# A change to a kernel

A Trainium2 kernel in raw Bass. Each change is traced through the code before it is run; then its result is given, and at the end why.

## The inputs

From the reference program:

~~~python
D_MODEL = 1024
BATCH = 1
SEQ = 512
DEPTH = 1
CHUNK = 64
QUERY_BLOCK = 2 * CHUNK
SB_HEADS = 8
SB_HEAD_DIM = 64
SB_WIDTH = SB_HEADS * SB_HEAD_DIM
CONV_GROUPS = 8
CONV_WIDTH = D_MODEL // 2
CONV_K = 3
N_BRANCHES = 2
IN_WIDTH = 3 * SB_WIDTH + 3 * CONV_WIDTH + N_BRANCHES * D_MODEL
PEER_HEADS = 8
PEER_QUERY_DIM = 256
PEER_HALF = PEER_QUERY_DIM // 2
N_KEYS = 128
N_EXPERTS = N_KEYS * N_KEYS
PEER_TOPK = 16
PEER_TOKEN_BLOCK = 128
RMS_EPS = 1e-6
kernel_name = 'hybrid_stickbreak_shortconv_peer'
_drawn_inputs = setup_inputs
def setup_inputs(seed: int = 0) -> dict:
    key = jax.random.key(seed)
    ks = jax.random.split(key, 16)
    f32 = jnp.float32
    nrm = lambda k, shape, s: jax.random.normal(k, shape, f32) * s
    return {
        'x': nrm(ks[0], (BATCH, SEQ, D_MODEL), 1.0),
        'norm_mix': 1.0 + nrm(ks[1], (DEPTH, D_MODEL), 0.02),
        'w_in': nrm(ks[2], (DEPTH, D_MODEL, IN_WIDTH), D_MODEL ** -0.5),
        'conv_w': nrm(ks[3], (DEPTH, CONV_K, 1, CONV_WIDTH), CONV_K ** -0.5),
        'conv_b': nrm(ks[4], (DEPTH, CONV_WIDTH), 0.01),
        'w_branch_a': nrm(ks[5], (DEPTH, SB_WIDTH, D_MODEL), SB_WIDTH ** -0.5),
        'w_branch_b': nrm(ks[6], (DEPTH, CONV_WIDTH, D_MODEL), CONV_WIDTH ** -0.5),
        'w_out': nrm(ks[7], (DEPTH, D_MODEL, D_MODEL), D_MODEL ** -0.5),
        'norm_ffn': 1.0 + nrm(ks[8], (DEPTH, D_MODEL), 0.02),
        'w_q': nrm(ks[9], (DEPTH, D_MODEL, PEER_HEADS * PEER_QUERY_DIM), D_MODEL ** -0.5),
        'sub_keys': nrm(ks[10], (DEPTH, PEER_HEADS, 2, N_KEYS, PEER_HALF), PEER_HALF ** -0.5),
        'expert_u': nrm(ks[11], (DEPTH, N_EXPERTS, D_MODEL), D_MODEL ** -0.5),
        'expert_v': nrm(ks[12], (DEPTH, N_EXPERTS, D_MODEL), PEER_HEADS ** -0.5),
        'final_norm': 1.0 + nrm(ks[13], (D_MODEL,), 0.02),
    }
def setup_inputs(seed=0):
    import zlib
    import numpy as np
    out = dict(_drawn_inputs(seed))
    spreads = {}
    factors = {'conv_b': 4.98, 'final_norm': 7.535, 'norm_ffn': 2.675}
    for name, (base, spread) in spreads.items():
        noise = np.random.default_rng([zlib.crc32(name.encode()), seed]).standard_normal(out[name].shape)
        drawn = base * np.exp(spread * noise) if base else spread * noise
        out[name] = __import__('jax').numpy.asarray(drawn.astype(out[name].dtype))
    for name, factor in factors.items():
        out[name] = (out[name] * factor).astype(out[name].dtype)
    return out
~~~

## The kernel

This version passes the check below. Parts that the changes do not touch are left out, as marked.

~~~python
from contextlib import ExitStack
import numpy as np
import concourse.bass as bass
from concourse import mybir
F = mybir.dt.float32
R = mybir.dt.float32r
U32 = mybir.dt.uint32
ALU = mybir.AluOpType
ACT = mybir.ActivationFunctionType
X = mybir.AxisListType.X
ds = bass.ds
P = 128
T = 512
D = 1024
NB = T // P
C = D // P
SBW = 512
CW = 512
HEADS = 8
PAIRS = HEADS // 2
HD = 64
CT = CW // P
KEYS = 128
LISTS = 16
TOPK = 16
EPS = 1e-6
# ... lines 27 to 29 left out
PRIMED = 1
# ... lines 31 to 45 left out
    def put(self, name, kb, shape, dt=F):
        return self.nc.alloc_sbuf_tensor_at(name, shape, dt, offset=self.base + int(kb * KB))
def mix_program(nc, sem, psum, m, a, acc, sT, const, u_raw, u_in, u_view, score, rank, gain, st):
    ident, iota, tri, ones, causal, gap, vecs = (const[k] for k in (
        "ident", "iota", "tri", "ones", "causal", "gap", "vecs"))
    xh, xl = sT
# ... lines 52 to 57 left out
    xn = m.put("xn", 84, [P, NB, D])
# ... lines 59 to 68 left out
    v = m.put("v", 178, [P, NB, P])
# ... lines 70 to 72 left out
    cy = m.put("cy", 187, [P, T])
    ga = m.put("ga", 189, [P, T])
    gb = m.put("gb", 191, [P, T])
    ot = [m.put(f"ot{i}", 193 + 2 * i, [P, T]) for i in range(2)]
    keyT = m.put("keyT", 152, [P, LISTS, KEYS])
    key = m.put("key", 160, [P, LISTS, P])
    rows = m.put("rows", 197, [32, P])
# ... lines 80 to 85 stand in the diff
    var, rs, tmp = (st[:, i, :] for i in range(2, 5))
    pj = psum[0:3]
    zt = psum[3:6]
    av = psum[6]
    tp = psum[7]
    S = {n: sem(n) for n in (
        "rows_in key_in sq_done var_ready root_ready xn_ready vec_T vec_in xT_full xT_hi xT_lo "
        "vT_full v_ready z_full z_copied abs_done soft_done sp_ready sp_hi sp_lo t_full "
        "t_used arg_ready att_ready av_full av_hi av_lo cv_y cv_hi cv_lo "
        "mg_sum mg_hi mg_lo oT_full x_added sum_consts xn_more scales "
        "key_T key_ready s_full s_out gain_in consts vchain vmax conv wcol made raw_b").split()}
# ... lines 97 to 101 left out
    x_in = [sem(f"x_in{b}") for b in range(NB)]
    nb_ring = [psum[3], psum[5], psum[6], psum[7]]
# ... lines 104 to 106 left out
    w_a = a["w_branch_a"][0].rearrange("(c p) f -> p c f", p=P)
    w_b = a["w_branch_b"][0].rearrange("(c p) f -> p c f", p=P)
    L4 = 16
    with nc.Block() as block:
        @block.sync
        def _(sp_):
            for free in (*w_lo, *(S[n] for n in ("t_used", "av_lo", "x_added", "s_out", "oT_full", "s_full"))):
# ... lines 114 to 127 stand in the diff
            with sp_.Fori(0, PAIRS) as p:
                for slot, f0 in enumerate((Q0, K0, V0)):
                    load(slot, p * 2, w_in[:, :, ds(p * P + f0, P)])
                for slot, f0 in enumerate((CB0, CC0, CU0)):
                    load(slot, p * 2 + 1, w_in[:, :, ds(p * P + f0, P)])
            with sp_.Fori(0, C) as c:
                load(0, c + 8, w_in[:, :, ds(c * P + GA0, P)])
                load(1, c + 8, w_in[:, :, ds(c * P + GB0, P)])
                load(2, c + 8, w_a[:, :, ds(c * P, P)])
                sp_.dma_start(raw[2][:, 4:8, :], w_b[:, :, ds(c * P, P)]).then_inc(S["raw_b"], 16)
            sp_.wait_ge(S["av_hi"], PAIRS)
            sp_.dma_start(key[:], a["sub_keys"][0].rearrange("h q k c -> k (h q) c")).then_inc(S["key_in"], 16)
            with sp_.Fori(0, C // 2) as i:
                for slot in range(2):
                    load(slot, i + L4, w_o[:, :, ds(i * 2 * P + slot * P, P)])
            with sp_.Fori(0, LISTS // 2) as i:
                for slot in range(2):
                    load(slot, i + (L4 + C // 2), w_q[:, :, ds(i * 2 * P + slot * P, P)])
            sp_.wait_ge(S["x_added"], C + PRIMED)
            for i in range(2):
                sp_.dma_start(u_raw[i][:].unsqueeze(1), u_view[:, i:i + 1, :]).then_inc(u_in[i], 16)
        @block.gpsimd
        def _(pool):
# ... lines 151 to 162 left out
            last.then_inc(S["consts"], 1)
            pool.wait_ge(S["consts"], 1)
# ... lines 165 to 173 left out
            with pool.Fori(0, C) as c:
                for slot in range(3):
                    split(slot, c + (PAIRS + CT))
            with pool.Fori(L4, L4 + 12) as r:
# ... lines 178 to 180 left out
        def _(pe):
            def chunk(out, slot, hi, lo, i, at, first, last):
                for n, (w, x) in enumerate(((wh, hi), (wh, lo), (wl, hi))):
                    done = nc.tensor.matmul(out, w[slot][:, at, :], x[:, i, :],
                                            start=(first and n == 0), stop=(last and n == 2))
                return done
            def three_pass(out, slot, hi, lo, chunks, w0=0):
                for i in range(chunks):
                    last = chunk(out, slot, hi, lo, i, w0 + i, i == 0, i == chunks - 1)
                return last
            def project(slot, r, hi, lo):
# ... lines 192 to 215 stand in the diff
                if e == 0:
                    pe.wait_ge(S["t_used"], p * 2 + PRIMED)
                else:
                    pe.wait_ge(S["z_copied"], p * 2 + 1)
                h = slice(e * HD, (e + 1) * HD)
                for kb, o in ROW.items():
# ... lines 222 to 224 left out
            def sums(p, e):
# ... lines 226 to 228 left out
                for kb, o in ROW.items():
                    for jb in range(kb, NB):
                        for half in (sph, spl):
# ... lines 232 to 236 left out
            def outputs(p):
                pe.wait_ge(S["av_lo"], p + PRIMED)
                pe.wait_ge(S["v_ready"], p + 1)
                for e in range(2):
                    h = slice(e * HD, (e + 1) * HD)
                    pe.wait_ge(S["att_ready"], p * 2 + e + 1)
                    for kb in range(NB):
                        last = nc.tensor.matmul(av[h, kb * P:], v[:, kb, h], z[:, e, ROW[kb]:ROW[kb] + T - kb * P],
                                                start=(kb == 0), stop=(kb == NB - 1))
                last.then_inc(S["av_full"], 1)
            def transpose_v(p):
                pe.wait_ge(taken[2], p * 2 + 1)
                for b in range(NB):
                    last = nc.tensor.transpose(tp[:, b * P:(b + 1) * P], vT[:, b * P:(b + 1) * P], ident[:])
                last.then_inc(S["vT_full"], 1)
            pe.wait_ge(S["consts"], 1)
# ... lines 253 to 259 stand in the diff
                    sums(before, 0)
                project(1, r, xh, xl)
                if before is not None:
                    sums(before, 1)
                project(2, r, xh, xl)
                if before is not None:
                    outputs(before)
                scores(p, 0)
                project(0, r + 1, xh, xl)
                transpose_v(p)
                scores(p, 1)
                project(1, r + 1, xh, xl)
                project(2, r + 1, xh, xl)
            pair(0, 0)
            pe.wait_ge(S["sum_consts"], 1)
            with pe.Fori(1, PAIRS) as p:
                pair(p, p * 2, before=p - 1)
            def gated(r, before=None):
# ... lines 278 to 285 left out
                pe.wait_ge(S["cv_lo"], CT)
# ... lines 287 to 297 left out
            def transpose_out(slot, i):
                pe.wait_ge(taken[slot], i + (L4 + 1))
                pe.wait_ge(S["x_added"], i * 2 + slot + PRIMED)
# ... lines 301 to 326 left out
            def score_list(slot, i):
                pe.wait_ge(taken[slot], i + (L4 + C // 2 + 1))
                pe.wait_ge(S["s_out"], i * 2 + PRIMED)
                at = slice(i * 2 + slot, i * 2 + slot + 1) if isinstance(i, int) else ds(i * 2 + slot, 1)
                for b in range(NB):
                    last = nc.tensor.matmul(zt[slot][:, b * P:(b + 1) * P], ot[slot][:, b * P:(b + 1) * P],
# ... lines 333 to 339 stand in the diff
                project(0, i + (L5 + 1), xh, xl)
                score_list(1, i)
            project(1, L5 + LISTS // 2 - 1, xh, xl)
            score_list(0, LISTS // 2 - 1)
# ... lines 344 to 359 stand in the diff
                    nc.scalar.activation(xh[:, c, :], nb_ring[c % 4][:], ACT.Copy,
                                         scale=vecs[:, gain + c:gain + c + 1]).then_inc(S["xT_hi"], 1)
            def copy_scores(p, e):
                act.wait_ge(S["z_full"], p * 2 + e + 1)
                for b, n in enumerate((T, T, ZW - 2 * T)):
                    last = nc.scalar.activation(z[:, e, b * T:b * T + n], zt[b][:, 0:n], ACT.Copy)
                last.then_inc(S["z_copied"], 1)
            def softplus(p, e):
                act.wait_ge(S["abs_done"], p * 2 + e + 1)
                nc.scalar.activation(sp[:, e, :], sp[:, e, :], ACT.Exp, scale=-1.0).then_inc(S["soft_done"], 1)
                act.wait_ge(S["soft_done"], p * 4 + 2 * e + 1)
                nc.scalar.activation(sp[:, e, :], sp[:, e, :], ACT.Ln, bias=1.0).then_inc(S["soft_done"], 1)
            def softplus_hi(p, e):
                act.wait_ge(S["sp_ready"], p * 2 + e + 1)
                nc.scalar.activation(sph[:, e, :], sp[:, e, :], ACT.Copy).then_inc(S["sp_hi"], 1)
# ... lines 375 to 377 left out
            def attention_hi(p):
                act.wait_ge(S["av_full"], p + 1)
                nc.scalar.activation(ath[:, ds(p, 1), :] if not isinstance(p, int) else ath[:, p:p + 1, :],
                                     av[:], ACT.Copy).then_inc(S["av_hi"], 1)
            def take(slot, r, out, func=ACT.Copy, scale=1.0):
                act.wait_ge(tile_done[slot], r + 1)
                nc.scalar.activation(out, pj[slot][:], func, scale=scale).then_inc(taken[slot], 1)
            def high(slot, r):
                act.wait_ge(raw_in[slot], r * 16 + 16)
                act.wait_ge(tile_done[slot], r)
                nc.scalar.activation(wh[slot][:], raw[slot][:], ACT.Copy).then_inc(w_hi[slot], 1)
# ... lines 389 to 404 stand in the diff
                nc.scalar.activation(cvh[:, at, :], cy[:].unsqueeze(1), ACT.Copy).then_inc(S["cv_hi"], 1)
            def pair(p, r, before=None):
                high(2, r)
                take(0, r, qT[:], scale=HD ** -0.5)
                high(0, r + 1)
                take(1, r, kT[:])
# ... lines 411 to 433 left out
            def gated(r, c, before=None):
# ... lines 435 to 451 left out
                nc.scalar.activation(mgh[:, at, :], ga[:].unsqueeze(1), ACT.Copy).then_inc(S["mg_hi"], 1)
                act.wait_ge(S["mg_lo"], c + 1)
            gated(R0, 0, before=PAIRS - 1)
            with act.Fori(R0 + 1, L4) as r:
                gated(r, r - R0)
            def take_keys(g):
                act.wait_ge(S["key_T"], g + 1)
                nc.scalar.activation(keyT[:, 4 * g:4 * g + 4, :], zt[1 + g % 2][:], ACT.Copy).then_inc(S["key_ready"], 1)
            take_keys(0)
            take_keys(1)
            with act.Fori(0, C // 2 - 1) as i:
                for slot in range(2):
                    act.wait_ge(S["oT_full"], i * 2 + PRIMED)
                    take(slot, i + L4, ot[slot][:])
                    high(slot, i + (L4 + 1))
# ... lines 467 to 483 stand in the diff
            with act.Fori(0, LISTS // 2 - 1) as i:
                for slot in range(2):
                    take_query(i, slot)
                    high(slot, i + (L4 + C // 2 + 1))
            for slot in range(2):
                take_query(LISTS // 2 - 1, slot)
            nc.scalar.preload_act_table_set("gelu_and_others")
        @block.vector
        def _(dve):
            done = [0]
            def chain(ins):
# ... lines 495 to 517 stand in the diff
                    nc.vector.scalar_tensor_tensor(xl[:, c, :], nb_ring[c % 4][:], vecs[:, gain + c:gain + c + 1],
                                                   xh[:, c, :].bitcast(F), ALU.mult,
                                                   ALU.subtract).then_inc(S["xT_lo"], 1)
            chain(nc.vector.memset(cz[:, 0:2], 0.0))
# ... lines 522 to 528 stand in the diff
                nc.vector.tensor_copy(v[:], tp[:].rearrange("p (b f) -> p b f", b=NB)).then_inc(S["v_ready"], 1)
            def diagonals(x, e):
                return (x[:, e, 0:2 * T].rearrange("p (b q) -> p b q", b=2)[:, :, 0:P],
                        x[:, e, ROW[3]:ROW[3] + 2 * P].rearrange("p (b q) -> p b q", b=2))
            def wide(mask):
                return mask[:].unsqueeze(1).broadcast_to([P, 2, P])
            def magnitudes(p, e):
                dve.wait_ge(S["z_copied"], p * 2 + e + 1)
                nc.vector.scalar_tensor_tensor(sp[:, e, :], z[:, e, :], -1.0, z[:, e, :], ALU.mult,
                                               ALU.max).then_inc(S["abs_done"], 1)
            def soft(p, e):
                dve.wait_ge(S["soft_done"], p * 4 + 2 * e + 2)
                nc.vector.scalar_tensor_tensor(sp[:, e, :], z[:, e, :], 0.0, sp[:, e, :], ALU.max,
                                               ALU.add).then_inc(S["vmax"], 1)
                dve.wait_ge(S["vmax"], p * 2 + e + 1)
                for part in diagonals(sp, e):
                    last = nc.vector.tensor_tensor(part, part, wide(causal), ALU.mult)
# ... lines 546 to 549 left out
            def arguments(p):
                for e in range(2):
                    dve.wait_ge(S["t_full"], p * 2 + e + 1)
                    for b, n in enumerate((T, T, ZW - 2 * T)):
                        last = nc.vector.tensor_tensor(z[:, e, b * T:b * T + n], z[:, e, b * T:b * T + n],
# ... lines 555 to 557 left out
                    for part in diagonals(z, e):
                        last = nc.vector.scalar_tensor_tensor(part, part, 0.0, wide(gap), ALU.min, ALU.add)
# ... lines 560 to 566 left out
            def convolve(t):
# ... lines 568 to 576 left out
                nc.vector.tensor_tensor(cz[:, 2:2 + T], pj[2][:], cc[:], ALU.mult).then_inc(taken[2], 1)
# ... lines 578 to 581 left out
                nc.vector.tensor_tensor(cy[:], cy[:], cb[:], ALU.mult).then_inc(S["cv_y"], 1)
# ... lines 583 to 598 left out
            with dve.Fori(1, PAIRS) as p:
# ... lines 600 to 602 left out
            with dve.Fori(0, C) as c:
                dve.wait_ge(taken[1], c + (PAIRS + CT + 1))
                dve.wait_ge(tile_done[2], c + (PAIRS + CT + 1))
                nc.vector.tensor_tensor(gb[:], gb[:], zt[0][:], ALU.mult)
                nc.vector.tensor_tensor(ga[:], ga[:], pj[2][:], ALU.mult).then_inc(taken[2], 1)
                dve.wait_ge(taken[2], c + (PAIRS + CT + 1))
                nc.vector.tensor_tensor(ga[:], ga[:], gb[:], ALU.add).then_inc(S["mg_sum"], 1)
# ... lines 610 to 621 stand in the diff
                    dve.wait_ge(S["s_full"], h * 2 + slot + 1 + PRIMED)
                    nc.vector.tensor_copy(score[:, :, h * 2 + slot:h * 2 + slot + 1, :],
                                          zt[slot][:].rearrange("p (b o k) -> p b o k", b=NB, o=1)).then_inc(S["s_out"], 1)
                    if h:
                        if slot == 0:
                            dve.wait_ge(S["s_out"], h * 2 + PRIMED)
                        for k in range(6 * slot, 6 * slot + 6):
                            rank(dve, h - 1, k)
            dve.wait_ge(S["s_out"], LISTS + PRIMED)
            dve.wait_ge(S["gain_in"], 16)
def rank_stage(nc, sem, m, score):
# ... lines 633 to 640 left out
    EACH = 33
    best8, rest8 = slice(0, 8), slice(8, 16)
    flat_c, flat_l = (t[:].rearrange("p u x y -> p u (x y)") for t in (cand, cleft))
    def rank(dve, g, k):
# ... lines 645 to 651 left out
        v, n0 = nc.vector, EACH * g
        parts = [(i, q, score[:, b, 2 * h + q, :], picks[:, s, h, 2 + q, :]) for i, (b, h, s) in enumerate(of) for q in range(2)]
# ... lines 654 to 657 left out
        elif k == 1:
            dve.wait_ge(ranked, n0 + 4)
# ... lines 660 to 664 left out
        elif k == 3:
            dve.wait_ge(ranked, n0 + 12)
            for i, q, _, _ in parts:
                v.max(top[:, i, q, rest8], left[:, i, q, :]).then_inc(ranked, 1)
        elif k == 4:
            dve.wait_ge(ranked, n0 + 16)
            for i, q, _, place in parts:
                v.max_index(place[:, rest8], top[:, i, q, rest8], left[:, i, q, :]).then_inc(ranked, 1)
        elif k == 5:
            v.tensor_tensor(cand[:], top[:, :, 0, :].unsqueeze(3).broadcast_to([P, 2, TOPK, TOPK]),
                            top[:, :, 1, :].unsqueeze(2).broadcast_to([P, 2, TOPK, TOPK]), ALU.add).then_inc(ranked, 1)
        elif k == 6:
            dve.wait_ge(ranked, n0 + 21)
            for i in range(2):
                v.max(bests[i][:, best8], flat_c[:, i, :]).then_inc(ranked, 1)
        elif k == 7:
            dve.wait_ge(ranked, n0 + 23)
# ... lines 682 to 686 left out
        elif k == 9:
            dve.wait_ge(ranked, n0 + 25)
            for i in range(2):
                v.max(bests[i][:, rest8], flat_l[:, i, :]).then_inc(ranked, 1)
        elif k == 10:
            dve.wait_ge(ranked, n0 + 29)
            for i in range(2):
                v.max_index(pos[:, i, rest8], bests[i][:, rest8], flat_l[:, i, :]).then_inc(ranked, 1)
        elif k == 11:
            dve.wait_ge(ranked, n0 + 31)
# ... lines 697 to 701 left out
FIRST, EVERY = 12, 36
# ... lines 703 to 719 left out
        before = users.setdefault(k, [])
# ... lines 721 to 724 left out
def experts_program(nc, sem, psum, m, a, acc, sT, const, score, rank_of, gain, st, hd, gd, raw, u_in, u_view, out):
    rank, ranked, EACH, best, picks = rank_of
    ident, iota = const["ident"], const["iota"]
    xh, xl = sT
# ... lines 729 to 732 left out
    parts = [m.put(f"parts{i}", 128 + 4 * i, [P, 4, 2, KEYS]) for i in range(2)]
# ... lines 734 to 747 left out
    ring = [m.put(f"ring{i}", kb, [P, D]) for i, kb in enumerate((187.75, 191.75, 195.75, 199.75, 203.75, 104, 180))]
# ... lines 749 to 757 left out
    ss, var, rs, tmp = (fst[:, i, :] for i in range(4))
# ... lines 759 to 765 left out
    S = {n: sem(n) for n in (
        "picks_f eq_hot eq_key found index_ready exp_in exp_out gate_norm sel_ready selT_full selT_in gate_split hot_eq "
        "g_evac g_sum g_out x3_ready row_used dot_act weighed").split()}
# ... lines 769 to 771 left out
    Z = {n: sem("d_" + n) for n in "fn_in sum_full sq root vchain normed out var added".split()}
# ... lines 773 to 779 left out
    with nc.Block() as block:
        @block.sync
        def _(sp_):
            for free in (*ut_full, *u_mm, *h_done, *g_full, S["g_evac"], S["g_sum"], *v_lo, *w_lo):
                sp_.sem_inc(free, PRIMED)
            for free in (*h_out, S["g_out"]):
                sp_.sem_inc(free, PRIMED * 16)
            def load(r, buffers=range(4)):
                for s in buffers:
                    sp_.wait_ge(ut_full[s % 2], r * 2 + s // 2)
                    sp_.dma_start(raw[s][:].unsqueeze(1), uv[:, ds(r, 1), s, :]).then_inc(u_in[s], 16)
            def load_rows(s, at):
                sp_.dma_start(v_raw[s][:].rearrange("p j d -> p (j d)").unsqueeze(1), vv[:, at, :]).then_inc(v_in[s], 16)
            def load_acts(s, at):
                sp_.dma_start(dh[s][:].rearrange("p j t -> p (j t)").unsqueeze(1), hg[:, at, :]).then_inc(dh_in[s], 16)
# ... lines 795 to 800 left out
            sp_.wait_ge(S["selT_full"], DB)
# ... lines 802 to 807 left out
            sp_.wait_ge(S["g_out"], (DT // 32 + PRIMED) * 16)
# ... lines 809 to 811 left out
            for s in range(2):
                sp_.wait_ge(ut_full[s], HALF + PRIMED)
            sp_.dma_start(fnorm[:], a["final_norm"].unsqueeze(0).broadcast_to([P, D])).then_inc(Z["fn_in"], 16)
            for s in range(2):
                sp_.wait_ge(h_out[s], (HALF + PRIMED) * 16)
            with sp_.Fori(1, ROUNDS) as r:
                for s in range(2):
                    sp_.wait_ge(w_lo[s], r + PRIMED)
                    load_acts(s, ds(r * 2 + s, 1))
                    load_gates(s, ds(r * 2 + s, 1))
                    sp_.wait_ge(v_lo[s], r + PRIMED)
                    load_rows(s, ds(r * 2 + s, 1))
            for n, b in enumerate((SPARSE, *range(DB))):
                sp_.wait_ge(Z["normed"], n + 1)
                sp_.dma_start(out[0, b * P:(b + 1) * P, :], acc[:, b, :]).then_inc(Z["out"], 16)
            sp_.wait_ge(Z["out"], NB * 16)
        @block.tensor
        def _(pe):
# ... lines 830 to 854 left out
            def spread(x, q=0):
                s, half = x // 2 % 2, x % 2
# ... lines 857 to 870 left out
            for b in range(DB):
                n0 = FIRST + EVERY * b
# ... lines 873 to 883 left out
            def down(s, r, first=False, final=False):
                pe.wait_ge(v_lo[s], r + 1 + PRIMED)
                pe.wait_ge(w_lo[s], r + 1 + PRIMED)
                for k in range(2 * DB):
                    b, half = k // 2, k % 2
# ... lines 889 to 909 left out
        def _(act):
            def high(n):
# ... lines 912 to 914 left out
                nc.scalar.activation(uh[s][:].rearrange("p c f -> p (c f)"), utp[s], ACT.Copy).then_inc(ut_hi[s], 1)
# ... lines 916 to 922 left out
            def floats(b):
                act.wait_ge(ranked, EACH * {SPARSE: 8, 1: 12, 2: 16}[b])
                at = slice(0, 2) if b == SPARSE else slice(b - 1, b)
                nc.scalar.activation(pick_f[:, at], picks[:, at, :, 2:4, :], ACT.Copy).then_inc(S["picks_f"], 1)
# ... lines 927 to 933 left out
            def keep(b):
                act.wait_ge(S["selT_full"], b + 1)
                nc.scalar.activation(selT[:, :, b * P:(b + 1) * P], gp[:, 0:2 * P].rearrange("p (q t) -> p q t", q=2),
                                     ACT.Copy).then_inc(S["selT_in"], 1)
            def hi(k):
                s = k % 2
                act.wait_ge(S["hot_eq"], k + 1)
                for n in range(8):
                    t = 8 * k + n
                    last = nc.scalar.activation(hot[s][:, n, 1, :], hot[s][:, n, 2, :].bitcast(F), ACT.Copy,
                                                scale=gate_hi[:, t:t + 1].bitcast(F))
                last.then_inc(hot_hi[s], 1)
            def evac(x):
                k, half = x // 2, x % 2
                act.wait_ge(g_full[k % 2], k // 2 * 2 + half + 1 + PRIMED)
                if x >= 2:
                    act.wait_ge(S["g_sum"], x - 1 + PRIMED)
                nc.scalar.activation(parts[half][:].rearrange("p n g k -> p (n g k)"), gp, ACT.Copy).then_inc(S["g_evac"], 1)
# ... lines 952 to 955 left out
            def rows_hi(s, r):
                act.wait_ge(v_in[s], r * 16 + 16)
                nc.scalar.activation(vh[s][:], v_raw[s][:], ACT.Copy).then_inc(v_hi[s], 1)
            def weights_hi(s, r):
                act.wait_ge(w_f[s], r + 1)
                nc.scalar.activation(wh[s][:], dh[s][:], ACT.Copy).then_inc(w_hi[s], 1)
# ... lines 962 to 998 left out
            def norm(n, b):
                nc.scalar.activation(psum[:, 6 * T:8 * T], acc[:, b, :], ACT.Square, accum_out=ss[:, b:b + 1]).then_inc(Z["sq"], 1)
                act.wait_ge(Z["var"], n + 1)
                nc.scalar.activation(rs[:, b:b + 1], var[:, b:b + 1], ACT.Sqrt).then_inc(Z["root"], 1)
# ... lines 1003 to 1009 left out
        def _(pool):
# ... lines 1011 to 1021 left out
            def keys(b, p):
                half, q = slice(p // 2 * 4, p // 2 * 4 + 4), p % 2
# ... lines 1024 to 1027 left out
                nc.gpsimd.tensor_tensor(view, view, of.broadcast_to([P, HEADS // 2, TOPK, TOPK]), ALU.mult).then_inc(S["eq_key"], 1)
            def lo(k):
# ... lines 1030 to 1032 left out
                nc.gpsimd.tensor_tensor(low_, low_.bitcast(F), gate_lo[:, 8 * k:8 * k + 8].unsqueeze(2).broadcast_to([P, 8, KEYS]),
                                        ALU.mult).then_inc(hot_lo[s], 1)
            def gather(x):
                n0 = x % 8 * 4
# ... lines 1037 to 1039 left out
                nc.gpsimd.tensor_tensor(grid[:, :, n0:n0 + 4].rearrange("p k n -> p n k"), parts[x % 2][:, :, 0, :],
                                        parts[x % 2][:, :, 1, :], ALU.add).then_inc(S["g_sum"], 1)
# ... lines 1042 to 1060 left out
        def _(dve):
# ... lines 1062 to 1066 left out
            def places(b, p):
                half, q = slice(p // 2 * 4, p // 2 * 4 + 4), p % 2
# ... lines 1069 to 1077 left out
            def found(b, p):
                half, q = slice(p // 2 * 64, p // 2 * 64 + 64), p % 2
                dve.wait_ge(S["eq_key"], ORDER[b] * 4 + p + 1)
                nc.vector.tensor_reduce(sel[:, ORDER[b] % 2, q, half], eq[p % 2][:], X, ALU.add).then_inc(S["found"], 1)
            def address():
                dve.wait_ge(S["found"], 4)
                nc.vector.scalar_tensor_tensor(index[:], sel[:, 0, 0, :], float(KEYS), sel[:, 0, 1, :], ALU.mult,
                                               ALU.add).then_inc(S["index_ready"], 1)
            def gate_in(b):
                gates = sel[:, ORDER[b] % 2, 2, :].rearrange("p (h k) -> p h k", h=HEADS)
                of = best[:, 0 if b == SPARSE or b == 1 else 1]
                nc.vector.tensor_tensor(gates, of, of[:, :, 0:1].broadcast_to([P, HEADS, TOPK]), ALU.subtract).then_inc(S["exp_in"], 1)
            def gate_out(b):
# ... lines 1091 to 1093 left out
                nc.vector.tensor_reduce(total[:, 0, :], gates, X, ALU.add).then_inc(S["gate_norm"], 1)
                dve.wait_ge(S["gate_norm"], 2 * n + 1)
                nc.vector.reciprocal(total[:, 1, :], total[:, 0, :]).then_inc(S["gate_norm"], 1)
                dve.wait_ge(S["gate_norm"], 2 * n + 2)
                to = gate3[:].rearrange("p (h k) -> p h k", h=HEADS) if b == SPARSE else gates
                scaled = nc.vector.tensor_tensor(to, gates, total[:, 1, :].unsqueeze(2).broadcast_to([P, HEADS, TOPK]), ALU.mult)
                if b != SPARSE:
                    dve.wait_ge(S["found"], 4 * n + 4)
                    scaled.then_inc(S["sel_ready"], 1)
                else:
                    scaled.then_inc(S["weighed"], 1)
# ... lines 1105 to 1120 left out
            def row(x):
# ... lines 1122 to 1125 left out
                if x < SLOTS:
                    nc.vector.scalar_tensor_tensor(at, at, 1.0, x3, ALU.mult, ALU.mult,
                                                   accum_out=dots[:, k:k + 1]).then_inc(S["row_used"], 1)
                else:
                    if x > SLOTS:
                        dve.wait_ge(S["row_used"], x)
                    nc.vector.scalar_tensor_tensor(acc3, at, weight[:, k:k + 1], acc3, ALU.mult, ALU.add).then_inc(S["row_used"], 1)
# ... lines 1133 to 1138 left out
            def weights(s, r):
# ... lines 1140 to 1142 left out
                nc.vector.tensor_tensor(w, w, dg[s][:].rearrange("p b j n -> p j b n"), ALU.mult).then_inc(w_f[s], 1)
            for n in range(STEPS):
# ... lines 1145 to 1148 left out
                elif n == 3:
                    nc.vector.scalar_tensor_tensor(x3, acc3, st[:, 3, SPARSE:SPARSE + 1], gain[:].rearrange("p (c f) -> p c f", c=C),
                                                   ALU.mult, ALU.mult).then_inc(S["x3_ready"], 1)
# ... lines 1152 to 1206 left out
            for z in range(1, 2 * ROUNDS):
# ... lines 1208 to 1210 left out
                if z == 1:
                    dve.wait_ge(S["dot_act"], 1)
                    dve.wait_ge(S["weighed"], 1)
                    nc.vector.tensor_tensor(weight[:], dots[:], gate3[:], ALU.mult).then_inc(S["weighed"], 1)
# ... lines 1215 to 1219 left out
            done = [0]
            def chain(ins):
                done[0] += 1
                ins.then_inc(Z["vchain"], 1)
                dve.wait_ge(Z["vchain"], done[0])
            def norm_out(n, b):
                va, r, t = (x[:, b:b + 1] for x in (var, rs, tmp))
                dve.wait_ge(Z["sq"], n + 1)
                nc.vector.tensor_scalar(va, ss[:, b:b + 1], 1.0 / D, EPS, ALU.mult, ALU.add).then_inc(Z["var"], 1)
# ... lines 1229 to 1234 left out
                nc.vector.scalar_tensor_tensor(acc[:, b, :], acc[:, b, :], r, fnorm[:], ALU.mult,
                                               ALU.mult).then_inc(Z["normed"], 1)
            dve.wait_ge(Z["fn_in"], 16)
            norm_out(0, SPARSE)
            for k in range(2 * DB):
                if k % 2 == 0 and k:
                    norm_out(k // 2, k // 2 - 1)
                b, half = k // 2, k % 2
                dve.wait_ge(Z["sum_full"], k + 1)
                part = acc[:, b, half * T:(half + 1) * T]
                nc.vector.tensor_tensor(part, part, sums[k], ALU.add).then_inc(Z["added"], 1)
            norm_out(DB, DB - 1)
def layer(nc, a, out):
    ctx = ExitStack()
    with ctx:
        def sem(name):
            return ctx.enter_context(nc.semaphore(name))
        psum = ctx.enter_context(nc.psum_tensor("psum", [P, 8 * T], F))
        banks = [psum[:, i * T:(i + 1) * T] for i in range(8)]
        m = Map(nc, (nc.sbuf_base + 63) // 64 * 64)
        acc = m.put("acc", 0, [P, NB, D])
# ... lines 1256 to 1261 left out
        gain = m.put("gain", 203.75, [P, D])
# ... lines 1263 to 1285 left out
~~~

## The check

Each version is built for the chip and then run in the instruction-level simulator with its race detector on. The run must end, and the outputs must be finite and agree with the reference within bounds. A version can fail by a data race, a semaphore race, a deadlock, NaN or inf, wrong values, a read of memory that it has not written, or a refusal by the build. The simulator fills memory that was never written with NaN and refuses most reads of bytes that still belong to an earlier tile.

## Change 1, to the kernel above

~~~diff
--- before.py
+++ after.py
@@ -80,6 +80,7 @@
     zeros = m.put("zeros", 199, [P, P])
     count = m.put("count", 199.5, [P, P], U32)
     squared = m.put("squared", 162, [P, NB, D])
+    scrap = m.put("scrap", 52, [P, NB, D])
     tri_r = m.put("tri_r", 200, [P, P], R)
     ones_r = m.put("ones_r", 200.5, [P, P], R)
     ss = st[:, 0:2, :]
@@ -114,14 +115,8 @@
                 sp_.sem_inc(free, PRIMED)
             for b in range(NB):
                 sp_.dma_start(acc[:, b, :], a["x"][0, b * P:(b + 1) * P, :]).then_inc(x_in[b], 16)
-            for r0, n, src in ((0, C, a["norm_mix"][0].rearrange("(c p) -> c p", p=P)),
-                               (8, C, a["norm_ffn"][0].rearrange("(c p) -> c p", p=P)),
-                               (16, 12, a["conv_w"][0].rearrange("k o (t p) -> (k o t) p", p=P)),
-                               (28, CT, a["conv_b"][0].rearrange("(t p) -> t p", p=P))):
-                sp_.dma_start(rows[r0:r0 + n, :], src).then_inc(S["rows_in"], 16)
-            sp_.dma_start(gain[:], a["norm_ffn"].broadcast_to([P, D])).then_inc(S["gain_in"], 16)
             def load(slot, r, src):
-                sp_.wait_ge(S["rows_in"], 64)
+                sp_.wait_ge(S["consts"], 1)
                 sp_.wait_ge(w_lo[slot], r + PRIMED)
                 n = src.shape[1]
                 sp_.dma_start(raw[slot][:, 0:n, :], src).then_inc(raw_in[slot], 16)
@@ -192,24 +187,32 @@
                 pe.wait_ge(w_lo[slot], r + 1 + PRIMED)
                 pe.wait_ge(taken[slot], r)
                 three_pass(pj[slot][:], slot, hi, lo, C).then_inc(tile_done[slot], 1)
-            def norm_project(first, n0, r):
+            def norm_transposes(c, blocks):
+                for b in blocks:
+                    last = nc.tensor.transpose(nb_ring[c % len(nb_ring)][:, b * P:(b + 1) * P],
+                                               xn[:, b, c * P:(c + 1) * P], ident[:])
+                if b == NB - 1:
+                    last.then_inc(S["xT_full"], 1)
+            def norm_project(first, r, parts):
                 ring = len(nb_ring)
-                pe.wait_ge(S["xn_ready"], n0 // 2)
-                pe.wait_ge(S["xn_more"], n0 // 2)
-                for c in range(C + ring - 1):
-                    done = c - (ring - 1)
-                    if done >= 0:
-                        pe.wait_ge(S["xT_lo"], first + done + 1)
-                    if c < C:
-                        for b in range(NB):
-                            last = nc.tensor.transpose(nb_ring[c % ring][:, b * P:(b + 1) * P],
-                                                       xn[:, b, c * P:(c + 1) * P], ident[:])
-                        last.then_inc(S["xT_full"], 1)
-                    if done == 0:
+                for ready, more, blocks in parts[:-1]:
+                    pe.wait_ge(S["xn_ready"], ready)
+                    if more:
+                        pe.wait_ge(S["xn_more"], more)
+                    for c in range(ring):
+                        norm_transposes(c, blocks)
+                for c in range(ring, C + ring):
+                    done = c - ring
+                    pe.wait_ge(S["xT_lo"], first + done + 1)
+                    if c == ring:
+                        ready, more, blocks = parts[-1]
+                        pe.wait_ge(S["xn_ready"], ready)
+                        pe.wait_ge(S["xn_more"], more)
                         pe.wait_ge(w_lo[0], r + 1 + PRIMED)
                         pe.wait_ge(taken[0], r)
-                    if done >= 0:
-                        last = chunk(pj[0][:], 0, xh, xl, done, done, done == 0, done == C - 1)
+                    last = chunk(pj[0][:], 0, xh, xl, done, done, done == 0, done == C - 1)
+                    if c < C:
+                        norm_transposes(c, blocks)
                 last.then_inc(tile_done[0], 1)
             def scores(p, e):
                 pe.wait_ge(taken[1], p * 2 + 1)
@@ -253,7 +256,7 @@
             pe.wait_ge(S["rows_in"], 64)
             nc.tensor.transpose(pj[0][:, 0:32], rows[:, :], ident[0:32, 0:32]).then_inc(S["vec_T"], 1)
             pe.wait_ge(S["vec_in"], 1)
-            norm_project(0, NB, 0)
+            norm_project(0, 0, ((2, 0, (0, 1)), (3, 1, (2, 3)), (4, 1, range(NB))))
             def pair(p, r, before=None):
                 if before is not None:
                     project(0, r, xh, xl)
@@ -333,7 +336,7 @@
                                             keyT[:, at, :], start=True, stop=True)
                 last.then_inc(S["s_full"], 1)
             L5 = L4 + C // 2
-            norm_project(C, 2 * NB, L5)
+            norm_project(C, L5, ((6, 3, range(NB)), (8, 5, range(NB))))
             with pe.Fori(0, LISTS // 2 - 1) as i:
                 project(1, i + L5, xh, xl)
                 score_list(0, i)
@@ -344,16 +347,6 @@
             score_list(1, LISTS // 2 - 1)
         @block.scalar
         def _(act):
-            def squares(half, columns):
-                for b in range(NB):
-                    nc.scalar.activation(squared[:, b, columns], acc[:, b, columns], ACT.Square,
-                                         accum_out=ss[:, half, b:b + 1]).then_inc(S["sq_done"], 1)
-            def normed(first):
-                act.wait_ge(S["var_ready"], first + 1)
-                nc.scalar.activation(rs, var, ACT.Sqrt).then_inc(S["root_ready"], 1)
-                act.wait_ge(S["scales"], first + 1)
-                for b in range(NB // 2, NB):
-                    nc.scalar.activation(xn[:, b, :], acc[:, b, :], ACT.Copy, scale=rs[:, b:b + 1]).then_inc(S["xn_more"], 1)
             def norm_hi(first, gain):
                 for c in range(C):
                     act.wait_ge(S["xT_full"], first + c + 1)
@@ -389,16 +382,26 @@
             def both_highs(c):
                 act.wait_ge(S["raw_b"], c * 16 + 16)
                 high(2, c + (PAIRS + CT))
+            for r0, n, src in ((0, C, a["norm_mix"][0].rearrange("(c p) -> c p", p=P)),
+                               (8, C, a["norm_ffn"][0].rearrange("(c p) -> c p", p=P)),
+                               (16, 12, a["conv_w"][0].rearrange("k o (t p) -> (k o t) p", p=P)),
+                               (28, CT, a["conv_b"][0].rearrange("(t p) -> t p", p=P))):
+                act.dma_start(rows[r0:r0 + n, :], src).then_inc(S["rows_in"], 16)
+            act.dma_start(gain[:], a["norm_ffn"].broadcast_to([P, D])).then_inc(S["gain_in"], 16)
             nc.scalar.preload_act_table_set("sqrt_and_others")
-            for b in range(NB):
-                act.wait_ge(x_in[b], 16)
-                nc.scalar.activation(squared[:, b, :], acc[:, b, :], ACT.Square,
-                                     accum_out=ss[:, 0, b:b + 1]).then_inc(S["sq_done"], 1)
-            normed(0)
+            for g in range(2):
+                for b in range(2 * g, 2 * g + 2):
+                    act.wait_ge(x_in[b], 16)
+                    nc.scalar.activation(squared[:, b, :], acc[:, b, :], ACT.Square,
+                                         accum_out=ss[:, 0, b:b + 1]).then_inc(S["sq_done"], 1)
+                act.wait_ge(S["var_ready"], g + 1)
+                nc.scalar.activation(rs[:, 2 * g:2 * g + 2], var[:, 2 * g:2 * g + 2], ACT.Sqrt).then_inc(S["root_ready"], 1)
             high(0, 0)
+            act.wait_ge(S["scales"], 2)
+            nc.scalar.activation(xn[:, NB - 1, 0:T], acc[:, NB - 1, 0:T], ACT.Copy, scale=rs[:, NB - 1:NB]).then_inc(S["xn_more"], 1)
+            norm_hi(0, 0)
             high(1, 0)
             nc.scalar.preload_act_table_set("natural_log_exp_and_others")
-            norm_hi(0, 0)
             def conv_hi(t):
                 at = slice(t, t + 1) if isinstance(t, int) else ds(t, 1)
                 act.wait_ge(S["cv_y"], t + 1)
@@ -467,17 +470,22 @@
             take_keys(2)
             take_keys(3)
             nc.scalar.preload_act_table_set("sqrt_and_others")
-            act.wait_ge(S["x_added"], C - 2 + PRIMED)
-            squares(0, slice(0, D - 2 * P))
             act.wait_ge(S["oT_full"], C - 2 + PRIMED)
             take(0, L4 + C // 2 - 1, ot[0][:])
             high(0, L4 + C // 2)
             take(1, L4 + C // 2 - 1, ot[1][:])
             act.wait_ge(S["x_added"], C + PRIMED)
-            squares(1, slice(D - 2 * P, D))
-            normed(1)
+            for b in range(NB // 2, NB):
+                nc.scalar.activation(squared[:, b, D - 2 * P:D], acc[:, b, D - 2 * P:D], ACT.Square,
+                                     accum_out=ss[:, 1, b:b + 1]).then_inc(S["sq_done"], 1)
+            act.wait_ge(S["var_ready"], 3)
+            nc.scalar.activation(rs, var, ACT.Sqrt).then_inc(S["root_ready"], 1)
+            act.wait_ge(S["scales"], 3)
+            for half in (slice(0, T), slice(T, D)):
+                for b in range(NB // 2, NB):
+                    nc.scalar.activation(xn[:, b, half], acc[:, b, half], ACT.Copy, scale=rs[:, b:b + 1]).then_inc(S["xn_more"], 1)
+            norm_hi(C, C)
             high(1, L4 + C // 2)
-            norm_hi(C, C)
             def take_query(i, slot):
                 act.wait_ge(S["s_full"], i * 2 + PRIMED)
                 take(slot, i + (L4 + C // 2), ot[slot][:])
@@ -495,23 +503,23 @@
                 done[0] += 1
                 ins.then_inc(S["vchain"], 1)
                 dve.wait_ge(S["vchain"], done[0])
-            def normed(first):
-                if first == 0:
-                    dve.wait_ge(S["sq_done"], NB)
-                else:
-                    dve.wait_ge(S["sq_done"], 3 * NB)
-                    chain(nc.vector.tensor_tensor(ss[:, 0, :], ss[:, 0, :], ss[:, 1, :], ALU.add))
-                nc.vector.tensor_scalar(var, ss[:, 0, :], 1.0 / D, EPS, ALU.mult, ALU.add).then_inc(S["var_ready"], 1)
-                dve.wait_ge(S["root_ready"], first + 1)
-                chain(nc.vector.reciprocal(rs, rs))
-                chain(nc.vector.tensor_tensor(tmp, rs, rs, ALU.mult))
-                chain(nc.vector.tensor_tensor(tmp, tmp, var, ALU.mult))
-                chain(nc.vector.tensor_scalar(tmp, tmp, -0.5, 1.5, ALU.mult, ALU.add))
-                nc.vector.tensor_tensor(rs, rs, tmp, ALU.mult).then_inc(S["scales"], 1)
-                dve.wait_ge(S["scales"], first + 1)
-                for b in range(NB // 2):
-                    nc.vector.tensor_scalar(xn[:, b, :], acc[:, b, :], rs[:, b:b + 1], None,
-                                            ALU.mult).then_inc(S["xn_ready"], 1)
+            def scales(nth, blocks):
+                va, r, t = (x[:, blocks] for x in (var, rs, tmp))
+                nc.vector.tensor_scalar(va, ss[:, 0, blocks], 1.0 / D, EPS, ALU.mult, ALU.add).then_inc(S["var_ready"], 1)
+                dve.wait_ge(S["root_ready"], nth)
+                chain(nc.vector.reciprocal(r, r))
+                chain(nc.vector.tensor_tensor(t, r, r, ALU.mult))
+                chain(nc.vector.tensor_tensor(t, t, va, ALU.mult))
+                chain(nc.vector.tensor_scalar(t, t, -0.5, 1.5, ALU.mult, ALU.add))
+                nc.vector.tensor_tensor(r, r, t, ALU.mult).then_inc(S["scales"], 1)
+                dve.wait_ge(S["scales"], nth)
+            def scaled(b, columns):
+                nc.vector.tensor_scalar(xn[:, b, columns], acc[:, b, columns], rs[:, b:b + 1], None,
+                                        ALU.mult).then_inc(S["xn_ready"], 1)
+            def squares(half, blocks, columns):
+                for b in blocks:
+                    nc.vector.scalar_tensor_tensor(scrap[:, b, columns], acc[:, b, columns], 1.0, acc[:, b, columns], ALU.mult,
+                                                   ALU.mult, accum_out=ss[:, half, b:b + 1]).then_inc(S["sq_done"], 1)
             def norm_lo(first, gain):
                 for c in range(C):
                     dve.wait_ge(S["xT_hi"], first + c + 1)
@@ -522,7 +530,14 @@
             dve.wait_ge(S["vec_T"], 1)
             nc.vector.tensor_copy(vecs[:], pj[0][:, 0:32]).then_inc(S["vec_in"], 1)
             dve.wait_ge(S["vec_in"], 1)
-            normed(0)
+            for g in range(2):
+                dve.wait_ge(S["sq_done"], 2 * g + 2)
+                scales(g + 1, slice(2 * g, 2 * g + 2))
+                scaled(2 * g, slice(0, D))
+                if g == 0:
+                    scaled(1, slice(0, D))
+                else:
+                    scaled(NB - 1, slice(T, D))
             norm_lo(0, 0)
             def take_v(p):
                 dve.wait_ge(S["vT_full"], p + 1)
@@ -610,12 +625,25 @@
                 dve.wait_ge(S["mg_hi"], c + 1)
                 nc.vector.tensor_tensor(mgl[:, ds(c, 1), :], ga[:].unsqueeze(1), mgh[:, ds(c, 1), :].bitcast(F),
                                         ALU.subtract).then_inc(S["mg_lo"], 1)
-            with dve.Fori(0, C) as c:
+            def add_out(c):
                 dve.wait_ge(S["oT_full"], c + 1 + PRIMED)
-                part = acc[:, :, ds(c * P, P)]
+                part = acc[:, :, slice(c * P, c * P + P) if isinstance(c, int) else ds(c * P, P)]
                 nc.vector.tensor_tensor(part, part, tp[:].rearrange("p (b f) -> p b f", b=NB),
                                         ALU.add).then_inc(S["x_added"], 1)
-            normed(1)
+            with dve.Fori(0, C - 2) as c:
+                add_out(c)
+            dve.wait_ge(S["x_added"], C - 2 + PRIMED)
+            squares(0, range(NB), slice(0, D - 2 * P))
+            add_out(C - 2)
+            add_out(C - 1)
+            dve.wait_ge(S["x_added"], C + PRIMED)
+            squares(1, range(NB // 2), slice(D - 2 * P, D))
+            dve.wait_ge(S["sq_done"], 3 * NB)
+            chain(nc.vector.tensor_tensor(ss[:, 0, :], ss[:, 0, :], ss[:, 1, :], ALU.add))
+            scales(3, slice(0, NB))
+            for half in (slice(0, T), slice(T, D)):
+                for b in range(NB // 2):
+                    scaled(b, half)
             norm_lo(C, C)
             for h in range(HEADS):
                 for slot in range(2):
~~~

### Trace

1. Hunks in order.
- `scrap` at 52 KiB, `[P, NB, D]`, 16 KiB, ending at 68.
- Sync loses the four `rows` DMAs and the `gain` DMA; `load` waits on `consts` instead of `rows_in`.
- PE: `norm_transposes` is new, and `norm_project` takes parts of (ready, more, blocks), with `chunk` now ahead of the transposes. Banks are psum[3], [5], [6], [7] and pj[0].
- Both `norm_project` calls get new counts.
- ACT: old `squares`/`normed` are gone. It issues the small DMAs, works in two groups, writes half of xn block 3, and runs `norm_hi` ahead of `high(1, …)`.
- ACT, second norm: squares of blocks 2 and 3 in the last 256 columns, one Sqrt, then xn in halves.
- DVE: `scales`, `scaled`, `squares`, a two-group first norm, a split `add_out` loop, and the rest of the second norm.

2. Are there waits left over from the moved DMAs? PE still waits `rows_in` 64, met by four ACT DMAs of 16, all of which must finish. Rows 0-7, 8-15, 16-27 and 28-31 fill all 32. `gain_in` 16 has one producer. ACT issues these before any wait of its own, and a plain fp32 copy from ACT is legal. In the ACT function `gain` is rebound only as a parameter of `norm_hi`, so the name resolves to the tensor. `load` waiting on `consts` 1 needs only the Pool increment. The old `rows_in` wait never ordered raw against any compute write, so nothing that relied on it is exposed.

3. First norm counts. ACT squares b=0,1 bring `sq_done` to 2; DVE waits 2 and increments `var_ready` to 1; ACT Sqrt on `rs[:, 0:2]` makes `root_ready` 1; DVE finishes with `scales` 1. For g=1 the values are 4, 2, 2, 2. Can ACT's Sqrt on columns 2:4 collide with DVE? DVE reads or rewrites rs columns 0:2; in `st` ACT's second group writes only ss columns 2,3 and rs 2:4, which are disjoint bytes. DVE's own read-after-write steps wait on `vchain` or `scales`, and `va` is complete because `root_ready` follows ACT's wait on `var_ready`.

4. Who writes each piece of xn? `scaled(0)`: `xn_ready` 1. `scaled(1)`: 2. `scaled(2)` full: 3. `scaled(3, T:D)`: 4. ACT writes `xn[:, 3, 0:T]` after `scales` 2: `xn_more` 1. All 16 half-blocks' worth of columns are covered once.

5. PE, first norm. Part (2, 0, (0,1)): c=0..3 reads columns 0..511 of blocks 0,1, ready at 2. There b ends at 1, so `xT_full` is not raised. Part (3, 1, (2,3)): block 2 is ready at 3, block 3's first half at `xn_more` 1; b ends at 3, giving `xT_full` 1..4. At c=4: done=0, wait `xT_lo` 1, then `xn_ready` 4 and `xn_more` 1, which covers columns 512..1023; `blocks` becomes range(4). It runs chunk 0 and then transposes c=4 into nb_ring[0]. At c=7: `xT_lo` 4, bank psum[7]. At c=8..11: chunks 4..7 only, and the last is `xT_lo` 8. Nothing is skipped.

6. Do the split transposes harm a bank? Each bank receives two blocks, later two more; nothing accumulates there, and the Trainium skill (PSUM page) says clearing affects bits, not data. ACT reads bank c only after `xT_full` c+1, raised by that bank's last transpose; DVE reads it after `xT_hi`; PE rewrites it after `xT_lo` of that c. PE matmuls complete in program order. No two engines share a bank at once. The running group sits in pj[0], which `vec_in` has released.

7. Is there a cycle from moving `high(1, 0)` behind `norm_hi`? ACT in `norm_hi` at c=4 needs PE at c=4, which needs `w_lo[0]` 2 from the Pool split of slot 0, fed by `high(0, 0)`, already issued. Slot 1 is needed only by `project(1, 0)`, after the norm. The Pool lines after the constants are left out, but slot 0's split cannot need slot 1's high part on the printed order. The log/exp preload now follows `norm_hi`, which uses only Copy; Sqrt still runs under its own set.

8. End of mix, DVE. The loop does c=0..5, then waits `x_added` 7, so squares over columns 0:768 read finished sums. `sq_done` goes 4 to 8. `add_out(6)` waits `oT_full` 8, `add_out(7)` waits 9. PE's transpose for 6 needs `taken[0]` 20, from ACT's take that waits `oT_full` 7; no DVE square is involved except as delay. After `x_added` 9, `squares(1, 0..1)` adds 2 and ACT adds 2: total 12 = `3 * NB`. No wait sits between 4 and 12, so mixed producers cannot meet one early. The ss columns are split: ACT writes `ss[:, 1, 2:4]`, DVE the rest.

9. `scalar_tensor_tensor` with `accum_out`, mult/mult, is the form `row` uses for its dots, all fp32 in SBUF. A full-width square-sum is thus assembled: half 0 covers 768 columns, half 1 covers 256.

10. Who else owns 52..68 KiB? Most placements are left out. The output is discarded, so only aliasing matters. By then PE's gated work is behind `oT_full`. The known users (xn at 84, keyT at 152, squared at 162, small tiles from 187) are clear. A possible clash is with the `u_raw` DMAs, released by `x_added` 9 as `squares(1, …)` writes blocks 0,1 at 52..60; their address is not printed. A 32 KiB `score` would fit 52..84 exactly, below xn. Its DVE copies come after `sq_done` 12, which orders them behind scrap. Nothing printed shows an overlap.

11. Is ACT's write to `squared` safe against key at 160..168? Blocks 2 and 3 start at 170 and 174, and `take_keys(3)` precedes anyway.

12. Second norm counts. `scales(3, …)`: `var_ready` 3, `root_ready` 3, `scales` 3, matching ACT. DVE `xn_ready`: 5, 6 for first halves, 7, 8 for second. ACT `xn_more`: 2, 3, then 4, 5. PE parts (6, 3) and (8, 5) match exactly; c=0..3 use columns 0..511. Bank psum[7] was last read by `add_out(7)`, before `xn_ready` 6; psum[5] by `take_keys`, before `xn_more` 3. `taken[0]` 20 and `w_lo[0]` 22 come from the take and high already issued. `high(1, 20)` needs `tile_done[1]` 20, from a finished project, so its later place blocks nothing. `rs` ends full in st row 3, as the expert stage reads it.

13. Weighing. Counts, column coverage, bank handoffs and semaphore totals all agree. The riskiest new access is the `scrap` write at 52..68, whose neighbours are partly unseen; against `score` it is closed by `dve.wait_ge(S["sq_done"], 3 * NB)`. The forecast is a pass, with the residual doubt on aliasing with the `u_raw` loads.

Verdict before the run: it passes the check (chance of passing: 83 in 100).

### Result

The version passed the check. It also gave the right result on a Trainium2 chip.

## Why change 1 passed

A near version failed with a data race:

~~~text
RaceCondition: Single-core race (core 0)
WRITE(squared_110) without proper synchronization with prior op READ(key_106) which is PE instruction #1626, but this WRITE is only synchronized with PE instructions through #1625.
Prior Instruction I-1160 :  PE Matmult wait:S[key_ready]>=2 out=[dt.float32@psum_set+2048:[[4096, 128], [1, 128]]] in=[dt.float32@ident_52_set:[[128, 128], [1, 128]], dt.float32@key_106_set+1024:[[2048, 128], [1, 128]]] start_tensor_calc=True stop_tensor_calc=True is_transpose=True tile_size=(128, 128) tile_position=(0, 0) 
[cut]
~~~

From that version to this one:

~~~diff
--- before.py
+++ after.py
@@ -81,4 +81,5 @@
     count = m.put("count", 199.5, [P, P], U32)
     squared = m.put("squared", 162, [P, NB, D])
+    scrap = m.put("scrap", 52, [P, NB, D])
     tri_r = m.put("tri_r", 200, [P, P], R)
     ones_r = m.put("ones_r", 200.5, [P, P], R)
@@ -518,5 +519,5 @@
             def squares(half, blocks, columns):
                 for b in blocks:
-                    nc.vector.scalar_tensor_tensor(squared[:, b, columns], acc[:, b, columns], 1.0, acc[:, b, columns], ALU.mult,
+                    nc.vector.scalar_tensor_tensor(scrap[:, b, columns], acc[:, b, columns], 1.0, acc[:, b, columns], ALU.mult,
                                                    ALU.mult, accum_out=ss[:, half, b:b + 1]).then_inc(S["sq_done"], 1)
             def norm_lo(first, gain):
~~~

The easiest place to break was the discarded output of the squares that moved from ACT to DVE. `key` fills 160 to 168 KiB and `squared` 162 to 178, so block 0 of `squared` lies over lists 4 to 11. DVE's `squares(0, ...)` waits only on `x_added`, DVE's own count. Its order behind PE can come only from earlier DVE waits such as `oT_full` in `add_out`, and the message shows that this order stops one instruction short of the transpose. The near version wrote `squared` there. The message names a WRITE to `squared` against a PE transpose reading `key+1024`. Counted in elements, that is list 8 at 164 KiB, inside block 0's columns 0 to 767 (162 to 165 KiB). The writer's engine is cut off, but in the second norm ACT writes only blocks 2 and 3 of `squared`, and the differing lines move only DVE's writes. So the writer is DVE's square of block 0 in `squares(0, ...)`, ordered only through PE #1625 and not #1626.

The old ACT squares stood after `take_keys(2)` and `take_keys(3)`, whose `key_T` waits of 3 and 4 covered those reads. Here `scrap = m.put("scrap", 52, [P, NB, D])` takes DVE's writes to 52 to 68 KiB. In the second norm ACT still writes `squared`, but only blocks 2 and 3, which start at 170 KiB, and after `take_keys(3)`. The rule comes from the message and the code's offsets: an engine's write needs a wait or an explicit drain that covers earlier reads of the same bytes. The counts also agree: `sq_done` 12, `xn_ready` 6 and 8, `xn_more` 3 and 5.

The trace in hindsight. The forecast was right. Steps 5, 8 and 12 decided it with counts that hold on a recount. Step 11 clears ACT's `squared` writes, yet no step asks what DVE would have hit there, so the reason for `scrap` was missed.

Step 4 is false: "All 16 half-blocks' worth of columns". Four blocks of two halves make 8: seven from DVE, one from ACT.

Step 10 rested on unprinted placements ("A 32 KiB `score` would fit 52..84"); step 2 on the unseen address of `raw`; step 7 partly on left-out Pool lines. The pass settles, for the simulator, the doubt about `scrap` against the `u_raw` loads.

To carry over. When a computation with a throwaway output moves to another engine, compare that output's byte range with tiles placed over it, and check that the new engine's own waits cover their last readers, as the old engine's did.
